# A change to a kernel

A Trainium2 kernel in Tile for eight cores. Each change is traced through the code before it is run; then its result is given, and at the end why.

## The inputs

From the reference program:

~~~python
D_MODEL = 1024
BATCH = 1
SEQ = 512
DEPTH = 2
MLA_HEADS = 8
MLA_NOPE = 64
MLA_ROPE = 32
MLA_V = 64
MLA_QK = MLA_NOPE + MLA_ROPE
MLA_Q_RANK = 256
MLA_KV_RANK = 128
ROPE_THETA = 10000.0
Q_BLOCK = 128
MOBA_HEADS = 8
MOBA_HEAD_DIM = 64
MOBA_W = MOBA_HEADS * MOBA_HEAD_DIM
MOBA_BLOCK = 256
MOBA_TOPK = 3
MOBA_Q_CHUNK = 16
S5_GROUP = 16
S5_GROUPS = D_MODEL // S5_GROUP
S5_STATE = 64
S5_CHUNK = 128
DT_MIN = 1e-3
DT_MAX = 1e-1
D_FF = 4 * D_MODEL
EPS = 1e-6
N_EVEN = (DEPTH + 1) // 2
N_ODD = DEPTH // 2
IN_SIZES = [MLA_Q_RANK, MLA_KV_RANK, MLA_ROPE, MOBA_W, MOBA_W, MOBA_W]
IN_COLS = sum(IN_SIZES)
IN_SPLITS = [int(v) for v in np.cumsum(IN_SIZES)[:-1]]
MIX_WIDTH = MLA_HEADS * MLA_V + MOBA_W
kernel_name = "hybrid_mla_moba_s5_block"
~~~

The reference program's inputs, by name, type and shape, before any split over the cores:

~~~text
x: bfloat16 [1, 512, 1024]
mix_norm_g: bfloat16 [2, 1024]
ffn_norm_g: bfloat16 [2, 1024]
w_in: bfloat16 [1, 1024, 1952]
g_cq: bfloat16 [1, 256]
w_uq: bfloat16 [1, 256, 768]
g_ckv: bfloat16 [1, 128]
w_ukv: bfloat16 [1, 128, 1024]
g_qn_mla: bfloat16 [1, 96]
g_kn_mla: bfloat16 [1, 96]
g_qn_moba: bfloat16 [1, 64]
g_kn_moba: bfloat16 [1, 64]
w_o: bfloat16 [1, 1024, 1024]
lam_re: bfloat16 [1, 64, 64]
lam_im: bfloat16 [1, 64, 64]
log_dt: bfloat16 [1, 64]
b_re: bfloat16 [1, 64, 64, 16]
b_im: bfloat16 [1, 64, 64, 16]
c_re: bfloat16 [1, 64, 16, 64]
c_im: bfloat16 [1, 64, 16, 64]
d_skip: bfloat16 [1, 1024]
w_glu: bfloat16 [1, 1024, 2048]
w_ff1: bfloat16 [2, 1024, 4096]
w_ff2: bfloat16 [2, 4096, 1024]
~~~

## The kernel

This version passes the check below. Parts that the changes do not touch are left out, as marked.

~~~python
import numpy as np
import ml_dtypes
from concourse import mybir
import concourse.bass as bass
AF = mybir.ActivationFunctionType
ALU = mybir.AluOpType
AX = mybir.AxisListType
ET = mybir.EngineType
F32 = mybir.dt.float32
BF = mybir.dt.bfloat16
FH = mybir.dt.float16
ALL = ("core_a", "core_b", "hbm")
EPS = 1e-6
LN_EXP = "natural_log_exp_and_others"
GELU_TANH = "gelu_apprx_tanh_and_others"
def input_shard_spec():
    return {
        "w_uq": (None, None, ALL),
        "w_ukv": (None, None, ALL),
        "w_o": (None, None, ALL),
        "lam_re": (None, ALL, None),
        "lam_im": (None, ALL, None),
        "log_dt": (None, ALL),
        "b_re": (None, ALL, None, None),
        "b_im": (None, ALL, None, None),
# ... lines 26 to 32 stand in the diff
C_KS, C_K8, C_M4, C_ID, C_END = 0, 17, 81, 85, 213
def _constants():
    cf = np.zeros((128, C_END), np.float32)
    inv = (np.float32(10000.0) ** (-np.arange(16, dtype=np.float32) / np.float32(16))).astype(np.float32)
    ang = inv[:, None] * np.arange(512, dtype=np.float32)[None, :]
    c, s = np.cos(ang), np.sin(ang)
    ct = np.concatenate([c, c, -s, s]).astype(np.float32)
    p = np.arange(128)
    cf[:, C_KS:C_K8] = np.concatenate([np.arange(9), np.arange(8)[::-1]])[None, :]
    cf[:, C_K8:C_M4] = 8 * np.arange(64)[None, :]
    cf[:, C_M4:C_ID] = (p[:, None] // 32) == np.arange(4)[None, :]
    cf[:, C_ID:C_END] = np.eye(128)
    cb = np.zeros((128, 640), np.float32)
    cb[:, 0:128] = np.eye(128)
    cb[:, 128:256] = np.where(p[None, :] > p[:, None], -1e30, 0.0)
    cb[:, 256:384] = (p[:, None] % 32) == (p[None, :] % 32)
# ... lines 49 to 65 stand in the diff
            tc.psum_pool(name="ps", bufs=3) as pp:
# ... lines 67 to 73 stand in the diff
            buf("og", [128, 8, 256]), buf("xg0", [128, 8, 256]), buf("rv0", [128, 8, 256]),
            buf("gg", [128, 8, 256]), buf("xg1", [128, 8, 256]), buf("rv1", [128, 8, 256]),
            buf("fo", [128, 8, 2, 128]))
        st0, st1 = buf("st0", [8, 256], F32), buf("st1", [8, 256], F32)
        st2 = buf("st2", [128, 8, 2], F32)
        cg = qp.tile([128, 8, 2, 64], FH, name="cg", bufs=1)
        vg_ = qp.tile([128, 8, 64], FH, name="ckvg", bufs=1)
# ... lines 81 to 85 left out
        def send(dst, src, pat=None, a2a=False):
            sem = cc.sems[sem_i[0]]
            sem_i[0] += 1
            if a2a:
                inc = cc.remote_dma_broadcast_einops(dst, src, remote_sem=sem, rearrange=pat)
            else:
                inc = cc.remote_dma_broadcast_einops(dst, src, remote_sem=sem, repeat=pat)
# ... lines 93 to 99 stand in the diff
        V.memset(junk[:], 0.0)
        cb = wp.tile([128, 640], BF, name="cb")
        cf = wp.tile([128, C_END], F32, name="cf")
        gm = wp.tile([8, 128], BF, name="gm")
        gl = wp.tile([8, 128], BF, name="gl")
# ... lines 105 to 111 stand in the diff
        wuq = wp.tile([128, 2, 96], BF, name="wuq")
        wukv = wp.tile([128, 128], BF, name="wukv")
        Bd = [wp.tile([128, 4, 16], BF, name=f"Bd{i}") for i in range(2)]
        Cn = [wp.tile([128, 2, 64], BF, name=f"Cn{i}") for i in range(2)]
        mg = ins["mix_norm_g"]
# ... lines 117 to 132 stand in the diff
        for j in range(3):
            A.dma_start(out=wh[:, :, 64 * j:64 * j + 64],
                        in_=wi[:, bass.ds(apid * 64 + (416 + 512 * j), 64)].rearrange("(b p) c -> p b c", p=128))
        vpid = V.partition_id()
        G.dma_start(out=gt2[9:10, 0:64], in_=ins["g_qn_moba"][:, :])
        G.dma_start(out=gt2[10:11, 0:64], in_=ins["g_kn_moba"][:, :])
        G.dma_start(out=gt2[4:6, :], in_=ins["g_cq"][0].rearrange("(b p) -> b p", p=128))
        G.dma_start(out=gt2[6:7, :], in_=ins["g_ckv"][:, :])
# ... lines 141 to 154 stand in the diff
        BA = wp.tile([128, 2, 4, 8, 32], BF, name="BA")
        CA = wp.tile([128, 2, 4, 12, 32], BF, name="CA")
        V.memset(eps[:], EPS)
        V.memset(eps2[:], EPS * EPS)
        V.memset(onesf[:], 1.0)
        V.memset(epsf[:], EPS)
# ... lines 161 to 169 left out
        def gc(i):
            return gcol2[:, i:i + 1]
        def rsqrt_act(dst, src, scale=1.0, power=-0.5, bias=None):
            A.activation(dst, src, AF.Ln, bias=eps[0:dst.shape[0], :] if bias is None else bias, scale=scale)
            return A.activation(dst, dst, AF.Exp, scale=power)
        def dummies(n):
            scr = ps([128, 512], name="scr", tag="c")
            for _ in range(n):
                T.matmul(scr[:], lhsT=junk[:, 0:128], rhs=junk[:], start=True, stop=True)
# ... lines 179 to 182 left out
        xg = qp.tile([128, 8, 512], FH, name="xg", bufs=1)
        def x_tile(t):
            xps = ps([128, 8, 128], BF, "xps")
            for b in range(8):
                T.transpose(xps[:, b, :], xr[:, t, b * 128:(b + 1) * 128], identb)
            if t == 0:
                gm_t()
            V.tensor_tensor(xg[:, :, t * 128:(t + 1) * 128], xps[:], gcol[:, 0:8].unsqueeze(2).to_broadcast([128, 8, 128]),
# ... lines 191 to 197 stand in the diff
            V.tensor_scalar(dg[:, t], identb, ms4[:, t:t + 1], None, ALU.mult)
        pid = S.partition_id()
        S.dma_start(out=cso[:], in_=ct_d[:, bass.ds(pid * 64, 64)].rearrange("(k p) f -> p k f", p=32))
        S.dma_start(out=wuq[:], in_=ins["w_uq"][0].rearrange("(b p) c -> p b c", p=128))
        S.dma_start(out=wukv[:], in_=ins["w_ukv"][0])
        S.dma_start(out=CS[64:128, :], in_=ct_d[:, :])
        for i, bn in enumerate(("b_re", "b_im")):
# ... lines 205 to 211 stand in the diff
            for d in range(2):
                S.dma_start(out=Cn[i][:, d, :], in_=ins[cn_][0].rearrange("g o p -> (g o) p"))
        SCs = wp.tile([128, 2, 4, 17], F32, name="SCs")
        SC = wp.tile([128, 2, 4, 64], F32, name="SC")
        rtab = wp.tile([128, 2, 4, 32], F32, name="rtab")
        r8 = wp.tile([128, 4], F32, name="r8")
# ... lines 218 to 232 stand in the diff
        lr, li = gcol[:, 8:12], gcol[:, 12:16]
# ... lines 234 to 285 stand in the diff
            G.tensor_tensor(ak[:, 1], E[:], SCs[:, 0], ALU.mult)
            w = qp.tile([128, 2, 4], F32, name="w", bufs=1)
            nr = qp.tile([128, 4], F32, name="nr", bufs=1)
            G.tensor_scalar(nr[:], ak[:, 0, :, 1], -1.0, None, ALU.add)
            G.tensor_tensor(w[:, 0], nr[:], lr, ALU.mult)
            G.tensor_tensor(t4[:, 0], ak[:, 1, :, 1], li, ALU.mult)
            G.tensor_tensor(w[:, 0], w[:, 0], t4[:, 0], ALU.add)
# ... lines 293 to 303 left out
            G.tensor_tensor(wk[:, 1], wk[:, 1], t8[:, 1], ALU.add)
        def cprod(dst, a_, b_, k, o, G=G):
            sh = [128, 4, k, 16]
            av = [v.unsqueeze(2).to_broadcast(sh) for v in a_]
            bv = [v.unsqueeze(3).to_broadcast(sh) for v in b_]
            t1 = wp.tile([128, 4, 9, 16], F32, name="ct1", tag="ct1", bufs=1)
# ... lines 310 to 322 stand in the diff
                cp = ps([128, 128], BF, "cp", "b")
                T.transpose(cp[:], Cn[i][:].rearrange("p d f -> p (d f)"), identb)
                for g in range(2):
                    p = slice(64 * g, 64 * g + 64)
# ... lines 327 to 339 stand in the diff
                                        BA[:, ri, 2 * q2 + qq, 4 * sh:4 * sh + 4, :].rearrange("p s f -> p (s f)"), identb)
                    A.activation(TT[:, ri, 2 * q2:2 * q2 + 2], tps[:], AF.Copy)
        def tab_DE():
            dm = tp.tile([128, 4], BF, name="dm", bufs=1)
            V.tensor_scalar(dm[:], cf[:, C_M4:C_ID], gc(3), None, ALU.mult)
            dcp = ps([128, 4], name="dcp", tag="b")
# ... lines 346 to 359 left out
        Vt = ap.tile([128, 4, 128], BF, name="Vt")
        cT = qp.tile([128, 3, 64], FH, name="cT", bufs=1)
        kT = qp.tile([32, 64], FH, name="kT", bufs=1)
        rs4 = wp.tile([128, 4], F32, name="rs4")
        wo = wp.tile([128, 8, 128], BF, name="wo")
        w1, w2 = [], []
        for l in range(2):
            w1.append(wp.tile([128, 8, 512], BF, name=f"w1_{l}"))
            w2.append(wp.tile([128, 4, 1024], BF, name=f"w2_{l}"))
        wg = wp.tile([128, 8, 2, 128], BF, name="wg")
        def gate(t, src):
            V.tensor_copy(t, src)
# ... lines 372 to 387 left out
        def moba_qk(hh):
            p = ps([128, 256], name="qkp")
            for b in range(8):
                T.matmul(p[:], lhsT=wh[:, b, 0:128], rhs=xg[:, b, hh * 256:(hh + 1) * 256], start=b == 0, stop=b == 7)
            hBs[hh] = p
# ... lines 393 to 399 left out
        def moba_sq(hh):
            sq = qp.tile([128, 256], BF, name="sqm")
            A.activation(sq[:], hBs[hh][:], AF.Square, scale=0.125)
            return sq
        def moba_ss(hh, sq):
            p = ps([128, 256], name="ssm", tag="c")
            T.matmul(p[:], lhsT=onesb[:, 0:128], rhs=sq[:], start=True, stop=False)
            for t in range(2):
                T.matmul(p[:, t * 128:(t + 1) * 128], lhsT=epsf[:], rhs=dg[:, 2 * hh + t], start=False, stop=t == 1)
            rs = qp.tile([128, 256], F32, name="rsm")
            rsqrt_act(rs[:], p[:], bias=eps2[:])
            return rs
        def moba_n(hh, rs):
            cols = slice(hh * 256, (hh + 1) * 256)
            V.scalar_tensor_tensor(QT[0:64, 1, cols], hBs[hh][0:64], gq[0:64, 1:2], rs[0:64], ALU.mult, ALU.mult)
# ... lines 415 to 421 stand in the diff
                for b in range(8):
                    T.matmul(pc[0:m, j], lhsT=wsh[:, b, o:o + m], rhs=xo[:, b], start=b == 0, stop=b == 7)
            sq = qp.tile([128, 3, 64], BF, name="sqc", bufs=1)
            A.activation(sq[:], pc[:, 0:3], AF.Square)
            kr = qp.tile([32, 2, 64], F32, name="kr", bufs=1)
            V.tensor_tensor(kr[:], pc[0:32, 3:5], cso[:], ALU.mult)
            V.tensor_tensor(kr[:, 0], kr[:, 0], kr[:, 1], ALU.add)
            sp = ps([128, 3, 64], name="spc", tag="b")
# ... lines 430 to 433 left out
            rs = qp.tile([128, 3, 64], F32, name="rsc", bufs=1)
# ... lines 435 to 443 left out
        qks = {}
# ... lines 445 to 452 left out
        def mla_a(hh):
# ... lines 454 to 458 left out
            T.matmul(p[:, 1], lhsT=dup[:], rhs=kg[:, R4, :], start=False, stop=True)
            pv = ps([128, 2, 64], name="pv", tag="b")
            for t in range(2):
                T.matmul(pv[:, t], lhsT=vg_[:].rearrange("p r f -> p (r f)")[:, hh * 256 + t * 128:hh * 256 + (t + 1) * 128],
                         rhs=wukvg[:, 128:192], start=True, stop=True)
# ... lines 464 to 470 stand in the diff
            sp = ps([128, 2, 256], name="ssl", tag="c")
            for i in range(2):
# ... lines 473 to 478 stand in the diff
        on = ap.tile([128, 4, 128], BF, name="on")
        Ps, PTs, rinvs = {}, {}, {}
        def scores(h, i):
            n, k = (i + 1) * 128, (64 if h else 128)
            sp = ps([128, 512], name="sp")
            if i:
                T.matmul(sp[:, 0:i * 128], lhsT=QT[0:k, h, i * 128:n], rhs=KT[0:k, h, 0:i * 128], start=True, stop=True)
            T.matmul(sp[:, i * 128:n], lhsT=QT[0:k, h, i * 128:n], rhs=KT[0:k, h, i * 128:n], start=True, stop=False)
            T.matmul(sp[:, i * 128:n], lhsT=identb, rhs=cb[:, 128:256], start=False, stop=True)
            nm = ap.tile([128, 1], F32, name=f"nm{h}{i}")
            V.tensor_reduce(nm[:], sp[:, 0:n], AX.X, ALU.max, negate=True)
            P = ap.tile([128, 512], BF, name="P", tag="P", bufs=3)
            rsum = ap.tile([128, 1], F32, name=f"rsum{h}{i}")
            A.activation(P[:, 0:n], sp[:, 0:n], AF.Exp, bias=nm[:], accum_out=rsum[:])
            rinv = ap.tile([128, 1], F32, name=f"rinv{h}{i}")
            Ps[h, i], rinvs[h, i] = P, (rinv, rsum)
        def probs_t(h, i, act):
            n = (i + 1) * 128
            P = Ps[h, i]
            ptp = ps([128, 512], BF, "ptp", "c")
            for j in range(i + 1):
                T.transpose(ptp[:, j * 128:(j + 1) * 128], P[:, j * 128:(j + 1) * 128], identb)
            PT = ap.tile([128, 512], BF, name="PT", tag="PT", bufs=3)
            V.reciprocal(rinvs[h, i][0][:], rinvs[h, i][1][:])
            if act:
                A.activation(PT[:, 0:n], ptp[:, 0:n], AF.Copy)
            else:
                V.tensor_copy(PT[:, 0:n], ptp[:, 0:n])
            PTs[h, i] = PT
        def values(h, i):
            po = ps([128, 64], name="po", tag="b")
            for j in range(i + 1):
                T.matmul(po[:], lhsT=PTs[h, i][:, j * 128:(j + 1) * 128], rhs=Vt[:, j, 64 * h:64 * h + 64],
                         start=j == 0, stop=j == i)
            V.tensor_scalar(on[:, i, 64 * h:64 * h + 64], po[:], rinvs[h, i][0][:], None, ALU.mult)
        def attn_out(hh):
            op = ps([128, 256], BF, "op", "b")
            for t in range(2):
                T.transpose(op[:, t * 128:(t + 1) * 128], on[:, 2 * hh + t, :], identb)
            ob = ap.tile([128, 256], BF, name=f"ob{hh}")
            A.activation(ob[:], op[:], AF.Copy)
            send(og[hh][:], ob[:], "R p f -> S p R f")
        xo = qp.tile([128, 8, 64], FH, name="xo", bufs=1)
        dgo = qp.tile([128, 64], F32, name="dgo", bufs=1)
# ... lines 523 to 606 stand in the diff
        def stats_sq(xT_, hh):
            sq = tp.tile([128, 256], BF, name="sq")
            A.activation(sq[:], xT_[:, H(hh)], AF.Square)
            return sq
        def stats_send(sq, dst):
            sp = ps([1, 256], name="ssp", tag="b")
            T.matmul(sp[:], lhsT=ones1[:], rhs=sq[:], start=True, stop=True)
            sr = tp.tile([1, 256], F32, name="sr")
            V.tensor_copy(sr[:], sp[:])
            send(dst[:], sr[:], "R p f -> S (R p) f")
        def stats_row(src):
# ... lines 618 to 634 stand in the diff
            V.tensor_tensor(uT[:, 2 * m2:2 * m2 + 2, :], rl[:], rl[:], ALU.mult)
        def wo_step(hh):
            yp = ps([128, 256], name="yp", tag="b")
            for t in range(2):
                T.matmul(yp[:, t * 128:(t + 1) * 128], lhsT=xc[:, 2 * hh + t, :], rhs=identb, start=t == 0, stop=False)
            for r in range(8):
                T.matmul(yp[:], lhsT=wo[:, r, :], rhs=og[hh][:, r, :], start=False, stop=r == 7)
            pay = tp.tile([128, 256], BF, name="pay0")
            V.tensor_scalar(pay[:], yp[:], gc(1), None, ALU.mult)
            send(xg0[hh][:], pay[:], "R p f -> S p R f")
# ... lines 645 to 697 stand in the diff
                    for sh in range(2):
                        T.matmul(vp[:, ri, q, :], lhsT=TT[:, ri, q, sh, :], rhs=U[:, q, sh, :],
                                 start=sh == 0, stop=sh == 1)
            return U, vp
        def s5b(hh, vp):
            sin = SC[:, 0, :, hh * 32:32 + hh * 32].unsqueeze(1).to_broadcast([128, 2, 4, 32])
# ... lines 704 to 728 left out
        def s5y(hh, U):
# ... lines 730 to 740 left out
            gp = ps([128, 2, 4, 32], name="s5g", tag="b")
# ... lines 742 to 746 left out
        def gg_send(hh, gp):
            gt = tp.tile([128, 256], BF, name="gt")
            V.tensor_copy(gt[:], gp[:].rearrange("p a b c -> p (a b c)"))
            send(gg[hh][:], gt[:], "R p f -> S p R f")
        def glu_mm(hh):
            vg = ps([128, 2, 256], name="glu")
            for t in (1, 0):
                for r in range(8):
                    T.matmul(vg[:, t, :], lhsT=wg[:, r, t, :], rhs=gg[hh][:, r, :], start=r == 0, stop=r == 7)
            th = tp.tile([128, 256], F32, name="th", bufs=1)
            A.activation(th[:], vg[:, 1, :], AF.Tanh, scale=0.5)
            return vg, th
# ... lines 759 to 770 stand in the diff
            sp = ps([128, 2], name="ssp2", tag="b")
            for j in range(2):
                T.matmul(sp[:, j:j + 1], lhsT=sq[:, j * 128:(j + 1) * 128], rhs=ones1[:], start=True, stop=True)
# ... lines 774 to 780 stand in the diff
                         rhs=w2[1][:, m, dh * 512:(dh + 1) * 512], start=m == 0, stop=m == 3)
# ... lines 782 to 860 stand in the diff
        s5c(1, sc, U)
        gp = s5y(1, U)
        gg_send(1, gp)
        glu_stats(0)
        u0, p0 = new_u(), new_part()
        for m2 in range(2):
            ff1(1, xg1[0], u0, m2)
        vg, th = glu_mm(1)
        glu_out(1, vg, th)
# ... lines 870 to 888 stand in the diff
~~~

## The check

Each version is built for the chip and then run in the instruction-level simulator with its race detector on. The run must end, and the outputs must be finite and agree with the reference within bounds. A version can fail by a data race, a semaphore race, a deadlock, NaN or inf, wrong values, a read of memory that it has not written, or a refusal by the build. The simulator fills memory that was never written with NaN and refuses most reads of bytes that still belong to an earlier tile. Tile gives a tile its slot at its first write; tiles of one tag take their slots in the order in which the code first writes them, while other ready work may be reordered; a deadlock over slots is found when the kernel is built.

## Change 1, to the kernel above

~~~diff
--- before.py
+++ after.py
@@ -26,7 +26,6 @@
         "c_re": (None, ALL, None, None),
         "c_im": (None, ALL, None, None),
         "d_skip": (None, ALL),
-        "ffn_norm_g": (None, ALL),
         "w_ff1": (None, None, ALL),
         "w_ff2": (None, ALL, None),
     }
@@ -49,17 +48,18 @@
     cb[0:96, 384:512] = 1.0
     cb[0:32, 576:608] = np.eye(32)
     cb[0:32, 608:640] = np.eye(32)
-    return cf, cb.astype(ml_dtypes.bfloat16), ct
+    return cf, cb.astype(ml_dtypes.bfloat16), ct, np.eye(128).astype(ml_dtypes.bfloat16)
 def kernel(tc, ins, outs):
     nc = tc.nc
     MAN = {ET.PE, ET.Activation, ET.DVE, ET.Pool}
     V, A, G, T, S = nc.vector, nc.scalar, nc.gpsimd, nc.tensor, nc.sync
     out = outs[0][0]
     x = ins["x"][0]
-    cf_np, cb_np, ct_np = _constants()
+    cf_np, cb_np, ct_np, id_np = _constants()
     cf_d = nc.inline_tensor(cf_np, name="constf")
     cb_d = nc.inline_tensor(cb_np, name="constb")
     ct_d = nc.inline_tensor(ct_np, name="constt")
+    id_d = nc.inline_tensor(id_np, name="consti")
     def preload(name):
         tc.keep_in_program_order(A.preload_act_table_set(name))
     with tc.sbuf_pool(name="wts", bufs=1) as wp, tc.sbuf_pool(name="act", bufs=1) as ap, \
@@ -67,7 +67,7 @@
         qpool = tc.sbuf_pool(name="early", bufs=2)
         qp = qpool.__enter__()
         def ps(shape, dt=F32, name="ps", tag="a"):
-            return pp.tile(shape, dt, tag=tag, name=name, bufs=2 if tag == "c" else 3)
+            return pp.tile(shape, dt, tag=tag, name=name, bufs=4 if tag == "a" else 2)
         def buf(name, shape, dt=BF):
             return [ap.tile(shape, dt, name=f"{name}{h}") for h in range(2)]
         og, xg0, rv0, gg, xg1, rv1, fo = (
@@ -93,7 +93,6 @@
             cc.wait_inc(sem, inc, acquire=[dst])
         man = tc.manual_schedule(engines=MAN)
         man.__enter__()
-        preload(LN_EXP)
         xr = qp.tile([128, 4, 1024], BF, name="xr", bufs=1)
         xc = wp.tile([128, 4, 128], BF, name="xc")
         junk = wp.tile([128, 512], BF, name="junk")
@@ -105,7 +104,7 @@
         ldt = wp.tile([4, 2], BF, name="ldt")
         gt2 = wp.tile([32, 128], BF, name="gt2")
         gt3 = wp.tile([32, 128], BF, name="gt3")
-        CS = wp.tile([128, 512], F32, name="CS")
+        CS = qp.tile([128, 512], F32, name="CS", bufs=1)
         cso = wp.tile([32, 2, 64], F32, name="cso")
         wsh = qp.tile([128, 8, 448], BF, name="wsh", bufs=1)
         wh = qp.tile([128, 8, 192], BF, name="wh", bufs=1)
@@ -117,16 +116,23 @@
         wi = ins["w_in"][0]
         wi_sh = wi[:, 0:416].rearrange("(b p) c -> p b c", p=128)
         xt = x.rearrange("(t p) c -> p t c", p=128)
-        for t in range(4):
+        idn = wp.tile([128, 128], BF, name="idn")
+        identb = idn[:]
+        preload(LN_EXP)
+        S.dma_start(out=xr[:, 0], in_=xt[:, 0])
+        S.dma_start(out=idn[:], in_=id_d[:, :])
+        A.dma_start(out=gm[:], in_=mg[0].rearrange("(b p) -> b p", p=128))
+        S.dma_start(out=xr[:, 1], in_=xt[:, 1])
+        A.dma_start(out=ldt[:], in_=ins["log_dt"][0].rearrange("(q g) -> q g", g=2))
+        S.dma_start(out=gl[0:4, :], in_=ins["lam_re"][0].rearrange("(q g) p -> q (g p)", g=2))
+        S.dma_start(out=gl[4:8, :], in_=ins["lam_im"][0].rearrange("(q g) p -> q (g p)", g=2))
+        for t in range(2, 4):
             S.dma_start(out=xr[:, t], in_=xt[:, t])
-        A.dma_start(out=gm[:], in_=mg[0].rearrange("(b p) -> b p", p=128))
-        A.dma_start(out=cb[:], in_=cb_d[:, :])
-        A.dma_start(out=cf[:, 0:C_ID], in_=cf_d[:, 0:C_ID])
-        G.dma_start(out=ldt[:], in_=ins["log_dt"][0].rearrange("(q g) -> q g", g=2))
-        G.dma_start(out=gl[0:4, :], in_=ins["lam_re"][0].rearrange("(q g) p -> q (g p)", g=2))
-        G.dma_start(out=gl[4:8, :], in_=ins["lam_im"][0].rearrange("(q g) p -> q (g p)", g=2))
+        G.dma_start(out=cf[:, 0:C_ID], in_=cf_d[:, 0:C_ID])
+        G.dma_start(out=cb[:], in_=cb_d[:, :])
         V.memset(gt2[:], 0.0)
         V.memset(gt3[:], 0.0)
+        V.memset(CS[0:64, :], 1.0)
         for g in range(2):
             S.dma_start(out=wsh[:, 4 * g:4 * g + 4, 0:416], in_=wi_sh[:, 4 * g:4 * g + 4, :])
         apid = A.partition_id()
@@ -141,14 +147,13 @@
         for r, nm in ((7, "g_qn_mla"), (8, "g_kn_mla")):
             G.dma_start(out=gt2[r:r + 1, 0:96], in_=ins[nm][:, :])
             G.dma_start(out=gt2[r:r + 1, 96:128], in_=ins[nm][:, 64:96])
-        identb = cb[:, 0:128]
         identf = cf[:, C_ID:C_END]
         idh = wp.tile([128, 128], FH, name="idh")
         id4 = wp.tile([4, 4], F32, name="id4")
         eps = wp.tile([128, 1], F32, name="eps")
         eps2 = wp.tile([128, 1], F32, name="eps2")
-        onesf = wp.tile([128, 128], F32, name="onesf")
-        epsf = wp.tile([128, 128], F32, name="epsf")
+        onesf = qp.tile([128, 128], F32, name="onesf", bufs=1)
+        epsf = qp.tile([128, 128], F32, name="epsf", bufs=1)
         onesb = wp.tile([128, 384], BF, name="onesb")
         ones1 = wp.tile([128, 1], BF, name="ones1")
         ones8 = wp.tile([8, 128], F32, name="ones8")
@@ -191,7 +196,7 @@
                             ALU.mult)
         ms4 = wp.tile([128, 4], F32, name="ms4")
         dg = qp.tile([128, 4, 128], F32, name="dg", bufs=1)
-        jx = ap.tile([128, 1024], BF, name="jx", tag="P2", bufs=1)
+        jx = qp.tile([128, 1024], BF, name="jx", bufs=1)
         def x_ms(t):
             A.activation(jx[:], xr[:, t], AF.Square, scale=1.0 / 32, accum_out=ms4[:, t:t + 1])
         def x_dg(t):
@@ -205,7 +210,8 @@
             S.dma_start(out=Bd[i][:], in_=ins[bn][0].rearrange("(q g) p i -> (g p) q i", g=2))
         S.dma_start(out=cf[:, C_ID:C_END], in_=cf_d[:, C_ID:C_END])
         S.dma_start(out=gt3[0:1, :], in_=mg[1:2, bass.ds(pid * 128, 128)])
-        S.dma_start(out=gt3[1:3, :], in_=ins["ffn_norm_g"][:, :])
+        S.dma_start(out=gt3[1:2, :], in_=ins["ffn_norm_g"][0:1, bass.ds(pid * 128, 128)])
+        S.dma_start(out=gt3[8:16, :], in_=ins["ffn_norm_g"][1].rearrange("(b p) -> b p", p=128))
         S.dma_start(out=gt3[3:4, :], in_=ins["d_skip"][:, :])
         S.dma_start(out=xc[:], in_=x[:, bass.ds(pid * 128, 128)].rearrange("(t p) c -> p t c", p=128))
         for i, cn_ in enumerate(("c_re", "c_im")):
@@ -218,15 +224,12 @@
         E = wp.tile([128, 4, 17], F32, name="E")
         I2P, MAGIC = float(np.float32(1.0 / (2 * np.pi))), 12582912.0
         def angles(E_, pool, n, k, nm):
-            ph = pool.tile([128, 4, n], F32, name="ph" + nm, bufs=1)
             u = pool.tile([128, 2, 4, n], F32, name="u" + nm, bufs=1)
             m = pool.tile([128, 2, 4, n], F32, name="m" + nm, bufs=1)
-            E_.tensor_tensor(ph[:], aw[:, 1].unsqueeze(2).to_broadcast([128, 4, n]),
+            E_.tensor_tensor(u[:, 0], aw2[:].unsqueeze(2).to_broadcast([128, 4, n]),
                              k.unsqueeze(1).to_broadcast([128, 4, n]), ALU.mult)
-            E_.tensor_scalar(u[:, 0], ph[:], I2P, None, ALU.mult)
-            E_.tensor_scalar(u[:, 1], ph[:], I2P, 0.25, ALU.mult, ALU.add)
-            E_.tensor_scalar(m[:], u[:], MAGIC, None, ALU.add)
-            E_.tensor_scalar(m[:], m[:], MAGIC, None, ALU.subtract)
+            E_.tensor_scalar(u[:, 1], u[:, 0], 0.25, None, ALU.add)
+            E_.tensor_scalar(m[:], u[:], MAGIC, MAGIC, ALU.add, ALU.subtract)
             E_.tensor_tensor(u[:], u[:], m[:], ALU.subtract)
             return u
         dtx = qp.tile([4, 2, 64], F32, name="dtx", bufs=1)
@@ -234,52 +237,48 @@
         den = qp.tile([128, 4], F32, name="den", bufs=1)
         t4 = qp.tile([128, 2, 4], F32, name="t4", bufs=1)
         aw = wp.tile([128, 2, 4], F32, name="aw")
-        dummies(6)
+        aw2 = wp.tile([128, 4], F32, name="aw2")
+        dummies(4)
         x_tile(0)
+        V.tensor_copy(id4[:], identb[0:4, 0:4])
+        V.tensor_copy(idh[:], identb)
         x_ms(0)
+        A.activation(dtx[:], ldt[:].unsqueeze(2).to_broadcast([4, 2, 64]), AF.Exp)
         dummies(1)
         x_tile(1)
         x_ms(1)
-        dummies(1)
-        x_tile(2)
-        x_ms(2)
-        dummies(1)
-        x_tile(3)
-        A.activation(dtx[:], ldt[:].unsqueeze(2).to_broadcast([4, 2, 64]), AF.Exp)
-        x_ms(3)
-        V.tensor_copy(id4[:], identb[0:4, 0:4])
         glp = ps([128, 8], BF, "glp", "b")
         T.transpose(glp[:], gl[:], identb[0:8, 0:8])
         dps = ps([128, 4], name="dps", tag="b")
         T.matmul(dps[:], lhsT=dtx[:].rearrange("q g p -> q (g p)"), rhs=id4[:], start=True, stop=True)
-        for t in range(3):
-            x_dg(t)
+        x_tile(2)
+        x_ms(2)
         V.tensor_copy(gcol[:, 8:16], glp[:])
         V.tensor_tensor(aw[:, 0], lr, dps[:], ALU.mult)
         V.tensor_tensor(aw[:, 1], li, dps[:], ALU.mult)
-        x_dg(3)
+        V.tensor_scalar(aw2[:], aw[:, 1], I2P, None, ALU.mult)
         G.tensor_tensor(E[:], aw[:, 0].unsqueeze(2).to_broadcast([128, 4, 17]),
                         cf[:, C_KS:C_K8].unsqueeze(1).to_broadcast([128, 4, 17]), ALU.mult)
         us = angles(G, qp, 17, cf[:, C_KS:C_K8], "s")
         for g in range(2):
             G.tensor_copy(wsh[:, :, 416 + 16 * g:432 + 16 * g], wsh[:, :, 400 - 16 * g:416 - 16 * g])
+        dummies(1)
+        x_tile(3)
+        x_ms(3)
         A.activation(E[:], E[:], AF.Exp)
         A.activation(r8[:], aw[:, 0], AF.Exp, scale=8.0)
         preload("trig_and_small")
         A.activation(SCs[:], us[:], AF.Sin, scale=6.283185)
         preload(LN_EXP)
-        G.memset(BA[:], 0.0)
-        G.memset(CA[:], 0.0)
+        G.tensor_tensor(den[:], lr, lr, ALU.mult)
+        G.tensor_tensor(t4[:, 0], li, li, ALU.mult)
+        G.tensor_tensor(den[:], den[:], t4[:, 0], ALU.add)
         TT = wp.tile([128, 2, 4, 2, 128], BF, name="TT")
         DE = wp.tile([128, 4, 256], BF, name="DE")
         ak = wp.tile([128, 2, 4, 17], F32, name="ak")
         wk = wp.tile([128, 2, 4, 8], F32, name="wk")
         Cd = wp.tile([128, 3, 4, 16], F32, name="Cd")
         def tab_small():
-            G.tensor_tensor(den[:], lr, lr, ALU.mult)
-            G.tensor_tensor(t4[:, 0], li, li, ALU.mult)
-            G.tensor_tensor(den[:], den[:], t4[:, 0], ALU.add)
-            V.reciprocal(den[:], den[:])
             G.tensor_copy(rtab[:], r8[:].unsqueeze(1).unsqueeze(3).to_broadcast([128, 2, 4, 32]))
             G.memset(rtab[:, :, :, 0:1], 0.0)
             G.tensor_tensor(ak[:, 0], E[:], SCs[:, 1], ALU.mult)
@@ -310,13 +309,13 @@
             t2 = wp.tile([128, 4, 9, 16], F32, name="ct2", tag="ct2", bufs=1)
             t1, t2 = [t[:].rearrange("p q k f -> p (q k f)")[:, 0:64 * k]
                       .rearrange("p (q k f) -> p q k f", k=k, f=16) for t in (t1, t2)]
-            G.tensor_tensor(t1, av[0], bv[0], ALU.mult)
-            G.tensor_tensor(t2, av[1], bv[1], ALU.mult)
+            ops = [lambda: G.tensor_tensor(t1, av[0], bv[0], ALU.mult), lambda: G.tensor_tensor(t2, av[1], bv[1], ALU.mult)]
             for g in range(2):
                 p = slice(64 * g, 64 * g + 64)
-                G.tensor_tensor(dst(g), t1[p], t2[p], o)
+                ops.append(lambda g=g, p=p: G.tensor_tensor(dst(g), t1[p], t2[p], o))
+            return ops
         def tab_B(ri):
-            cprod(lambda g: BA[64 * g:64 * g + 64, ri, :, :, 16 * g:16 * g + 16],
+            return cprod(lambda g: BA[64 * g:64 * g + 64, ri, :, :, 16 * g:16 * g + 16],
                   [Bd[ri][:], Bd[1 - ri][:]], [wk[:, 0], wk[:, 1]], 8, ALU.add if ri else ALU.subtract)
         def tab_Cd():
             for i in range(2):
@@ -327,13 +326,16 @@
                     V.tensor_copy(Cd[p, i], cp[p, :].rearrange("p (q g o) -> p q g o", g=2, o=16)[:, :, g, :])
             V.tensor_scalar(Cd[:, 2], Cd[:, 1], -1.0, None, ALU.mult)
         def tab_C(ri, eng):
-            cprod(lambda g: CA[64 * g:64 * g + 64, ri, :, 3:12, 16 * g:16 * g + 16],
+            return cprod(lambda g: CA[64 * g:64 * g + 64, ri, :, 3:12, 16 * g:16 * g + 16],
                   [Cd[:, 2 if ri else 0], Cd[:, 0 if ri else 1]], [ak[:, 0, :, 0:9], ak[:, 1, :, 0:9]], 9, ALU.subtract,
                   eng)
-        def tab_TT():
-            for ri in range(2):
+        def run(ops):
+            for o in ops:
+                o()
+        def tab_TT(ri):
+            if True:
                 for q2 in range(2):
-                    tps = ps([128, 2, 2, 128], BF, "tps", "b")
+                    tps = ps([128, 2, 2, 128], BF, "tps", "c")
                     for qq in range(2):
                         for sh in range(2):
                             T.transpose(tps[:, qq, sh, :],
@@ -415,7 +417,7 @@
             V.tensor_tensor(KT[0:64, 1, cols], hBs[hh][64:128], rs[64:128], ALU.mult)
         def moba_vt(hh, p):
             for t in range(2):
-                A.activation(Vt[:, 2 * hh + t, 64:128], p[:, t], AF.Copy, scale=rs4[:, 2 * hh + t:2 * hh + t + 1])
+                V.tensor_scalar(Vt[:, 2 * hh + t, 64:128], p[:, t], rs4[:, 2 * hh + t:2 * hh + t + 1], None, ALU.mult)
         def own_a():
             pc = ps([128, 5, 64], name="pc")
             for j, o, m in ((0, 0, 128), (1, 128, 128), (2, 256, 128), (3, 384, 32), (4, 416, 32)):
@@ -464,7 +466,7 @@
             sq = qp.tile([128, 2, 256], BF, name="sql")
             A.activation(sq[:], p[:], AF.Square, scale=float(96 ** -0.5))
             V.tensor_tensor(QT[:, 0, hh * 256:(hh + 1) * 256], p[:, 0], CS[:, hh * 256:(hh + 1) * 256], ALU.mult)
-            A.activation(Vt[:, 2 * hh:2 * hh + 2, 0:64], pv[:], AF.Copy)
+            V.tensor_copy(Vt[:, 2 * hh:2 * hh + 2, 0:64], pv[:])
             qks[hh] = p, sq
         def mla_b(hh):
             p, sq = qks[hh]
@@ -473,6 +475,9 @@
                 T.matmul(sp[:, i], lhsT=cb[:, 384:512], rhs=sq[:, i], start=True, stop=True)
             rs = qp.tile([128, 2, 256], F32, name="rsl")
             rsqrt_act(rs[:], sp[:])
+            qks[hh] = p, rs
+        def mla_c(hh):
+            p, rs = qks[hh]
             q = QT[:, 0, hh * 256:(hh + 1) * 256]
             V.tensor_tensor(q, q, rs[:, 0], ALU.mult)
             V.tensor_tensor(KT[:, 0, hh * 256:(hh + 1) * 256], p[:, 1], rs[:, 1], ALU.mult)
@@ -523,84 +528,91 @@
         gq = wp.tile([128, 2], F32, name="gq")
         wuqg = wp.tile([128, 2, 128], FH, name="wuqg")
         wukvg = wp.tile([128, 192], FH, name="wukvg")
+        dup = wp.tile([32, 128], FH, name="dup")
         V.memset(wukvg[:, 64:128], 0.0)
-        dup = wp.tile([32, 128], FH, name="dup")
         V.tensor_copy(xo[:], xg[:, :, bass.ds(vpid * 64, 64)])
+        for t in range(4):
+            x_dg(t)
         V.tensor_copy(dgo[:], dg[:].rearrange("p t f -> p (t f)")[:, bass.ds(vpid * 64, 64)])
-        V.memset(CS[0:64, :], 1.0)
         V.tensor_copy(dup[:], cb[0:32, 512:640])
-        dummies(4)
+        dummies(5)
         own_a()
         load_wo()
         load_ffn(0, cT[0:1, 2, 0:1])
+        u8 = angles(G, wp, 64, cf[:, C_K8:C_M4], "8")
+        rsqrt_act(rs4[:], ms4[:])
         moba_qk(0)
         vp0 = moba_v(0)
-        gps2 = ps([128, 32], BF, "gps2", "b")
+        sq0 = moba_sq(0)
+        moba_qk(1)
+        gps2 = ps([128, 32], BF, "gps2", "c")
         T.transpose(gps2[:], gt2[:], identb[0:32, 0:32])
         V.tensor_copy(gcol2[:, 4:16], gps2[:, 4:16])
         V.scalar_tensor_tensor(gq[:, 0:1], gc(7), float(96 ** -0.5), gc(8), ALU.mult, ALU.mult)
         V.scalar_tensor_tensor(gq[:, 1:2], gc(9), float(64 ** -0.5), gc(10), ALU.mult, ALU.mult)
-        sq = moba_sq(0)
-        rsm0 = moba_ss(0, sq)
-        moba_qk(1)
+        rsm0 = moba_ss(0, sq0)
         mla_w()
+        sq1 = moba_sq(1)
         vp1 = moba_v(1)
-        rsqrt_act(rs4[:], ms4[:])
         moba_n(0, rsm0)
-        sq = moba_sq(1)
         moba_vt(0, vp0)
-        rsm1 = moba_ss(1, sq)
+        rsm1 = moba_ss(1, sq1)
         scores(1, 0)
+        V.reciprocal(den[:], den[:])
+        tab_small()
+        G.memset(BA[:], 0.0)
+        run(tab_B(0))
         mla_a(0)
-        scores(1, 1)
         moba_n(1, rsm1)
         moba_vt(1, vp1)
+        scores(1, 1)
         mla_b(0)
+        mla_a(1)
         probs_t(1, 0, False)
-        tab_small()
-        u8 = angles(G, wp, 64, cf[:, C_K8:C_M4], "8")
-        mla_a(1)
+        mla_b(1)
         probs_t(1, 1, False)
+        mla_c(0)
+        values(1, 0)
         scores(0, 0)
-        mla_b(1)
-        values(1, 0)
+        values(1, 1)
         scores(0, 1)
-        values(1, 1)
+        dummies(1)
         probs_t(0, 0, False)
+        scores(1, 2)
+        mla_c(1)
+        probs_t(0, 1, False)
+        values(0, 0)
         qpool.__exit__(None, None, None)
         tpool = tc.sbuf_pool(name="late", bufs=2)
         tp = tpool.__enter__()
-        dummies(1)
-        scores(1, 2)
-        probs_t(0, 1, True)
-        values(0, 0)
+        scores(0, 2)
         values(0, 1)
         attn_out(0)
-        tab_B(0)
+        run(tab_B(1))
+        probs_t(1, 2, False)
+        scores(1, 3)
         dummies(1)
-        scores(0, 2)
-        probs_t(1, 2, False)
-        dummies(1)
-        scores(1, 3)
+        probs_t(0, 2, True)
         values(1, 2)
-        probs_t(0, 2, False)
+        scores(0, 3)
+        values(0, 2)
+        tab_TT(0)
+        gf = wp.tile([128, 8], F32, name="gf")
         gps3 = ps([128, 32], BF, "gps3", "b")
         T.transpose(gps3[:], gt3[:], identb[0:32, 0:32])
         V.tensor_copy(gcol2[:, 0:4], gps3[:, 0:4])
+        V.tensor_copy(gf[:], gps3[:, 8:16])
         dummies(1)
-        scores(0, 3)
-        values(0, 2)
         probs_t(1, 3, True)
-        dummies(1)
+        probs_t(0, 3, False)
         values(1, 3)
-        probs_t(0, 3, True)
         values(0, 3)
         attn_out(1)
         x1 = tp.tile([128, 512], F32, name="x1", bufs=1)
         x2 = tp.tile([128, 512], F32, name="x2", bufs=1)
         x3 = tp.tile([128, 512], F32, name="x3", bufs=1)
         Hs = tp.tile([128, 2, 4, 65], BF, name="Hs", bufs=1)
-        G.memset(Hs[:, :, :, 0:1], 0.0)
+        V.memset(Hs[:, :, :, 0:1], 0.0)
         Gst = [tp.tile([128, 2, 4, 32], F32, name=f"Gst{h}", bufs=1) for h in range(2)]
         def H(hh):
             return slice(hh * 256, (hh + 1) * 256)
@@ -618,17 +630,18 @@
             bp = ps([128, 256], name="bp", tag="b")
             T.matmul(bp[:], lhsT=ones8[:], rhs=src[:], start=True, stop=True)
             return bp
-        def fold(rv):
-            sp = ps([128, 256], name="fsum", tag="b")
+        def fold(rv, res):
+            sp = ps([128, 256], name="fsum")
+            res(sp)
             for r in range(8):
-                T.matmul(sp[:], lhsT=identb, rhs=rv[:, r, :], start=r == 0, stop=r == 7)
+                T.matmul(sp[:], lhsT=identb, rhs=rv[:, r, :], start=False, stop=r == 7)
             return sp
         def ff1(l, xg, uT, m2):
             up = ps([128, 2, 256], name="up")
             for mm in range(2):
                 m = 2 * m2 + mm
                 for r in range(8):
-                    T.matmul(up[:, mm, :], lhsT=w1[l][:, r, m * 128:(m + 1) * 128], rhs=xg[:, r, :],
+                    T.matmul(up[:, mm, :], lhsT=(w1g if l else w1[0])[:, r, m * 128:(m + 1) * 128], rhs=xg[:, r, :],
                              start=r == 0, stop=r == 7)
             rl = tp.tile([128, 2, 256], BF, name="rl")
             A.activation(rl[:], up[:], AF.Relu)
@@ -645,53 +658,56 @@
             sq = tp.tile([128, 256], BF, name="sq")
             A.activation(sq[:], yp[:], AF.Square)
             A.activation(x1[:, H(hh)], yp[:], AF.Copy)
-            stats_send(sq, st0[hh])
+            return sq
         rinv0 = [None, None]
         def ms_row0(hh):
             bp = stats_row(st0[hh])
             row = tp.tile([128, 256], F32, name="row0")
-            V.tensor_scalar(row[:], bp[:], 1.0 / 1024, EPS, ALU.mult, ALU.add)
-            V.reciprocal(row[:], row[:])
+            rsqrt_act(row[:], bp[:], scale=1.0 / 1024, power=-1.0)
             rinv0[hh] = row
-        def ff2a(uT, part, b2):
+        def ff2a(hh, uT, part, b2):
             pp_ = ps([128, 2, 256], name="f2p", tag="c")
             for bb in range(2):
                 b = 2 * b2 + bb
                 for m in range(4):
                     T.matmul(pp_[:, bb, :], lhsT=w2[0][:, m, b * 128:(b + 1) * 128], rhs=uT[:, m, :],
                              start=m == 0, stop=m == 3)
-            if b2 % 2:
-                V.tensor_copy(part[:, 2 * b2:2 * b2 + 2, :], pp_[:])
-            else:
-                A.activation(part[:, 2 * b2:2 * b2 + 2, :], pp_[:], AF.Copy)
+            V.tensor_tensor(part[:, 2 * b2:2 * b2 + 2, :], pp_[:], rinv0[hh][:].unsqueeze(1).to_broadcast([128, 2, 256]),
+                            ALU.mult)
         def new_u():
             return tp.tile([128, 4, 256], BF, name="uT", tag="uT")
         def new_part():
             return tp.tile([128, 8, 256], BF, name="part", tag="part")
         def reduce0(hh):
-            sp = fold(rv0[hh])
-            d = tp.tile([128, 256], F32, name="d0")
-            V.tensor_tensor(d[:], sp[:], rinv0[hh][:], ALU.mult)
-            V.tensor_tensor(x2[:, H(hh)], d[:], x1[:, H(hh)], ALU.add)
-            return stats_sq(x2, hh)
+            sp = fold(rv0[hh], lambda p: T.matmul(p[:], lhsT=identf, rhs=x1[:, H(hh)], start=True, stop=False))
+            sq = tp.tile([128, 256], BF, name="sq")
+            A.activation(sq[:], sp[:], AF.Square)
+            hs = tp.tile([128, 8, 32], BF, name="hs")
+            V.tensor_scalar(hs[:].rearrange("p s c -> p c s"), sp[:].rearrange("p (c s) -> p c s", s=8), gc(0), None, ALU.mult)
+            A.activation(x2[:, H(hh)], sp[:], AF.Copy)
+            return sq, hs
         def s5_norm(hh):
-            bp = stats_row(st1[hh])
-            row = tp.tile([128, 256], F32, name="row")
+            bp = ps([128, 2, 32], name="bp1", tag="b")
+            for s4 in range(4):
+                T.matmul(bp[32 * s4:32 * s4 + 32], lhsT=ones8[:, 0:32],
+                         rhs=st1[hh][:].rearrange("r (c h f) -> r f h c", h=2, f=4)[:, s4], start=True, stop=True,
+                         tile_position=(0, 32 * s4))
+            row = tp.tile([128, 2, 32], F32, name="row")
             rsqrt_act(row[:], bp[:], scale=1.0 / 1024)
             preload(GELU_TANH)
             return row
-        def s5a(hh, row):
-            hs = tp.tile([128, 8, 32], BF, name="hs")
-            V.scalar_tensor_tensor(hs[:].rearrange("p s c -> p c s"), x2[:, H(hh)].rearrange("p (c s) -> p c s", s=8),
-                                   gc(0), row[:].rearrange("p (c s) -> p c s", s=8), ALU.mult, ALU.mult)
+        def s5u(hs):
             up = ps([128, 4, 64], name="s5u", tag="b")
             for q in range(4):
                 for s4 in range(4):
                     T.matmul(up[32 * s4:32 * s4 + 32, q, :], lhsT=identb[:, 32 * q:32 * q + 32],
                              rhs=hs[:].rearrange("p (h f) c -> p f h c", f=4)[:, s4], start=True, stop=True,
                              tile_position=(0, 32 * s4))
+            return up
+        def s5a(hh, up, row):
             U = tp.tile([128, 4, 2, 32], BF, name="U")
-            V.tensor_copy(U[:].rearrange("p q h c -> p q (h c)"), up[:])
+            V.tensor_tensor(U[:], up[:].rearrange("p q (h c) -> p q h c", h=2), row[:].unsqueeze(1).to_broadcast([128, 4, 2, 32]),
+                            ALU.mult)
             vp = ps([128, 2, 4, 32], name="s5v", tag="c")
             for ri in range(2):
                 for q in range(4):
@@ -759,12 +775,11 @@
         def glu_out(hh, vg, th):
             z = tp.tile([128, 256], F32, name="z", bufs=1)
             V.scalar_tensor_tensor(z[:], th[:], 1.0, vg[:, 0, :], ALU.add, ALU.mult)
-            V.scalar_tensor_tensor(x3[:, H(hh)].rearrange("p (c s) -> p c s", s=8),
-                                   z[:].rearrange("p (s c) -> p c s", s=8), 0.5,
-                                   x2[:, H(hh)].rearrange("p (c s) -> p c s", s=8), ALU.mult, ALU.add)
             pay = tp.tile([128, 256], BF, name="pay1")
-            V.tensor_scalar(pay[:], x3[:, H(hh)], gc(2), None, ALU.mult)
+            zr, xr_ = z[:].rearrange("p (s c) -> p c s", s=8), x2[:, H(hh)].rearrange("p (c s) -> p c s", s=8)
+            V.scalar_tensor_tensor(pay[:].rearrange("p (c s) -> p c s", s=8), zr, 0.5, xr_, ALU.mult, ALU.add)
             send(xg1[hh][:], pay[:], "R p f -> S p R f")
+            V.scalar_tensor_tensor(x3[:, H(hh)].rearrange("p (c s) -> p c s", s=8), zr, 0.5, xr_, ALU.mult, ALU.add)
         def glu_stats(hh):
             sq = tp.tile([128, 256], BF, name="sq2")
             A.activation(sq[:], x3[:, H(hh)], AF.Square)
@@ -774,7 +789,7 @@
             sr = tp.tile([128, 2], F32, name="sr2")
             V.tensor_copy(sr[:], sp[:])
             send(st2[hh][:], sr[:], "R p f -> S p R f")
-        def ff2b(uT, part, j, dh):
+        def ff2b(uT, part, j, dh, rs):
             pp_ = ps([128, 512], name="f2q", tag="c")
             for m in range(4):
                 T.matmul(pp_[:], lhsT=uT[:, m, j * 128:(j + 1) * 128],
@@ -782,79 +797,81 @@
             dst = part[:].rearrange("p s (j c) -> p s j c", j=2)[:, 4 * dh:4 * dh + 4, j, :]
             src = pp_[:].rearrange("p (s c) -> p s c", s=4)
             if dh:
-                V.tensor_copy(dst, src)
+                V.tensor_scalar(dst, src, rs[:, j:j + 1], None, ALU.mult)
             else:
-                A.activation(dst, src, AF.Copy)
+                A.activation(dst, src, AF.Copy, scale=rs[:, j:j + 1])
         def res_prep(hh):
             rs = tp.tile([128, 2], F32, name="rs2")
             V.tensor_reduce(rs[:], st2[hh][:].rearrange("p r j -> p j r"), AX.X, ALU.add)
             V.tensor_scalar(rs[:], rs[:], 1.0 / 1024, EPS, ALU.mult, ALU.add)
             V.reciprocal(rs[:], rs[:])
-            xp = ps([128, 2, 128], name="xp", tag="b")
-            for j in range(2):
-                T.transpose(xp[:, j, :], x3[:, hh * 256 + j * 128:hh * 256 + (j + 1) * 128], identf)
-            xk = tp.tile([128, 2, 128], F32, name="xk")
-            A.activation(xk[:], xp[:], AF.Copy)
-            return rs, xk
-        def final(hh, rs, xk):
-            sp = fold(rv1[hh])
+            return rs
+        def final(hh):
+            def res(p):
+                for j in range(2):
+                    T.matmul(p[:, j * 128:(j + 1) * 128], lhsT=x3[:, hh * 256 + j * 128:hh * 256 + (j + 1) * 128], rhs=identf,
+                             start=j == 0, stop=False)
+            sp = fold(rv1[hh], res)
             fin = tp.tile([128, 2, 128], BF, name="fin")
-            for j in range(2):
-                V.scalar_tensor_tensor(fin[:, j, :], sp[:, j * 128:(j + 1) * 128], rs[:, j:j + 1], xk[:, j, :],
-                                       ALU.mult, ALU.add)
+            V.tensor_copy(fin[:], sp[:].rearrange("p (j c) -> p j c", j=2))
             send(fo[hh][:], fin[:], "R p j c -> S p R j c")
             ov = out[hh * 256:(hh + 1) * 256, :].rearrange("(j p) (r c) -> p j r c", p=128, c=128)
             for j in range(2):
                 (S if j else A).dma_start(out=ov[:, j], in_=fo[hh][:, :, j, :])
         cr = tp.tile([128, 2, 4], F32, name="cr", bufs=1)
+        w1g = tp.tile([128, 8, 512], FH, name="w1g", bufs=1)
         preload("trig_and_small")
         A.activation(SC[:], u8[:], AF.Sin, scale=6.283185)
         preload(LN_EXP)
-        wo_step(0)
+        c0, c1 = tab_C(0, G), tab_C(1, G)
+        sq0 = wo_step(0)
         tab_Cd()
-        wo_step(1)
-        tab_B(1)
-        tab_C(0, G)
+        c0[0]()
+        sq1 = wo_step(1)
+        u0, p0 = new_u(), new_part()
+        u1, p1 = new_u(), new_part()
+        ff1(0, xg0[0], u0, 0)
+        stats_send(sq0, st0[0])
+        stats_send(sq1, st0[1])
         load_ffn(1, x1[0:1, 0:1])
-        gate(wg[0:1, 0, 0, 0:1], x1[0:1, 0:1])
-        gate(wg[0:1, 0, 1, 0:1], x1[0:1, 0:1])
         for t in range(2):
+            gate(wg[0:1, 0, t, 0:1], x1[0:1, 0:1])
             S.dma_start(out=wg[:, :, t, :],
                         in_=ins["w_glu"][0][:, bass.ds(pid * 128 + 1024 * t, 128)].rearrange("(b p) c -> p b c", p=128))
-        u0, p0 = new_u(), new_part()
-        for m2 in range(2):
-            ff1(0, xg0[0], u0, m2)
+        run(c0[1:])
+        run(c1)
+        ff1(0, xg0[0], u0, 1)
         ms_row0(0)
-        tab_TT()
-        tab_C(1, V)
-        ff2a(u0, p0, 0)
-        ff2a(u0, p0, 1)
+        tab_TT(1)
         ms_row0(1)
-        ff2a(u0, p0, 2)
-        ff2a(u0, p0, 3)
+        ff1(0, xg0[1], u1, 0)
+        for b2 in range(4):
+            ff2a(0, u0, p0, b2)
         send(rv0[0][:], p0[:], "R p S f -> S p R f", a2a=True)
-        u1, p1 = new_u(), new_part()
-        for m2 in range(2):
-            ff1(0, xg0[1], u1, m2)
-        sq = reduce0(0)
-        ff2a(u1, p1, 0)
-        ff2a(u1, p1, 1)
+        ff1(0, xg0[1], u1, 1)
+        tab_DE()
+        for b in range(8):
+            V.tensor_scalar(w1g[:, b, :], w1[1][:, b, :], gf[:, b:b + 1], None, ALU.mult)
+        for b2 in range(2):
+            ff2a(1, u1, p1, b2)
+        sq, hs = reduce0(0)
+        ff2a(1, u1, p1, 2)
         stats_send(sq, st1[0])
-        ff2a(u1, p1, 2)
-        ff2a(u1, p1, 3)
+        up = s5u(hs)
+        ff2a(1, u1, p1, 3)
         send(rv0[1][:], p1[:], "R p S f -> S p R f", a2a=True)
         row = s5_norm(0)
-        U, vp = s5a(0, row)
-        tab_DE()
+        U, vp = s5a(0, up, row)
         sc = s5b(0, vp)
         s5c(0, sc, U)
-        sq = reduce0(1)
         gp = s5y(0, U)
         preload(LN_EXP)
+        gg_send(0, gp)
+        sq, hs = reduce0(1)
         stats_send(sq, st1[1])
-        gg_send(0, gp)
+        up = s5u(hs)
         row = s5_norm(1)
-        U, vp = s5a(1, row)
+        U, vp = s5a(1, up, row)
         sc = s5b(1, vp)
         vg, th = glu_mm(0)
         glu_out(0, vg, th)
@@ -870,19 +887,19 @@
         r0 = res_prep(0)
         for j in range(2):
             for dh in range(2):
-                ff2b(u0, p0, j, dh)
+                ff2b(u0, p0, j, dh, r0)
         send(rv1[0][:], p0[:], "R p S f -> S p R f", a2a=True)
         glu_stats(1)
         u1, p1 = new_u(), new_part()
         for m2 in range(2):
             ff1(1, xg1[1], u1, m2)
         r1 = res_prep(1)
-        final(0, *r0)
+        final(0)
         for j in range(2):
             for dh in range(2):
-                ff2b(u1, p1, j, dh)
+                ff2b(u1, p1, j, dh, r1)
         send(rv1[1][:], p1[:], "R p S f -> S p R f", a2a=True)
-        final(1, *r1)
+        final(1)
         man.__exit__(None, None, None)
         cctx.__exit__(None, None, None)
         tpool.__exit__(None, None, None)
~~~

### Trace

1. The hunks, in order.
 - The spec drops `ffn_norm_g`, so each core holds all of it. `id_d` and `idn` are added, and `identb` now views `idn`.
 - PSUM tags become a=4, b=2, c=2. Input loads are reordered.
 - CS, onesf, epsf and jx move to pool "early". gt3 gets rows 1 and 8:16.
 - `angles` uses `aw2`. The x_tile/x_ms order changes. `G.memset(BA)` and `G.memset(CA)` leave the prologue. den's sums move earlier.
 - `cprod` returns a list of lambdas. `tab_TT(ri)` moves to tag c. `moba_vt` and the first Vt copy go to V. `mla_b` splits into `mla_b` and `mla_c`. The attention schedule is rearranged.
 - `fold` takes a residual. `ff2a` scales by rinv0. `s5u`, `bp1`, `gf` and `w1g` are new. `ff2b` scales by rs. The late schedule is rearranged.

2. PSUM budget: 4+2+2 = 8 banks, as 3+3+2 was. Does tag a stick? Its printed order is pc, qkp0, qkp1, sp(1,0), p of mla_a(0), sp(1,1), p of mla_a(1), sp(0,0) and so on, with the `moba_v` tiles possibly among them (their tag is left out). Counting them as tag a, sp(1,0) is sixth and has qkp0 released before it, last read by `moba_n(0, rsm0)`, which stands earlier. Before mla_a(0) vp0 is freed too, by `moba_vt(0, vp0)`; before sp(1,1) qkp1, by `moba_n(1, rsm1)`; before mla_a(1) vp1, by `moba_vt(1, vp1)`; before sp(0,1) mla_a(0)'s p, by `mla_c(0)`; before sp(0,2) mla_a(1)'s p, by `mla_c(1)`. Every release precedes its waiter.

3. Does tag b at two slots stick? glp and dps are read by the V copies and products after x_tile(2), which uses tag a. Later `up = s5u(hs)` holds one slot while bp1 takes the other; ssp was already copied out in `stats_send`. `s5a` reads up before `s5y` takes s5g. If `moba_v` uses b, vp0 and vp1 fill it, and `pv` of mla_a(0) follows `moba_vt(0, vp0)`. What `mla_w` takes is left out. The printed lines show no cycle.

4. P and PT have three slots. P order: (1,0),(1,1),(0,0),(0,1),(1,2),(0,2),(1,3),(0,3). The fourth waits on probs_t(1,0), the sixth on probs_t(0,0), the eighth on probs_t(1,2); all are earlier. PT's fourth waits on values(1,0), its seventh on values(0,1), its eighth on values(1,2); all are earlier too.

5. Are scores(0,0) fed normalized data? `mla_c(0)` rewrites QT and KT columns 0:256 first, and scores(0,2) follows `mla_c(1)`. Yes.

6. Gains of the second FFN: `pay1` no longer carries gc(2). `w1g[:, b]` is w1[1][:, b] times gf[:, b], and gf comes from gt3 rows 8:16, the eight 128-wide pieces of `ffn_norm_g[1]`. Row block b of w1 meets xg1 block r=b. Gain row 1 comes from `ffn_norm_g[0:1, bass.ds(pid * 128, 128)]`, the core's own piece. The values agree.

7. Accumulation in `final`: the j=0 residual has start, j=1 has none. The Trainium skill's PSUM page states that `first_mm` clears the written bits of the whole 2 KiB bank over the written quadrants, so j=1's columns overwrite and the eight fold matmuls add. x3 as lhsT against identf gives token-by-feature, the layout of rv1. In `reduce0` the residual covers all 256 columns with start. Both are sound.

8. Is the deferred row scale consistent? bp1 places s4 at partitions 32*s4, with `"r (c h f) -> r f h c"`. U's partitions are also 32*s4 and its free order is h, c, so row and up match. rinv0 is set by `ms_row0(0)` and `ms_row0(1)` before ff2a(0) and ff2a(1), and relu squared takes power -1.0. Matches.

9. `cprod` tiles: `c0, c1 = tab_C(0, G), tab_C(1, G)` names two ct1 tiles of a one-slot tag before either is written. Slots come at first write: c0[0] writes the first, `run(c0[1:])` writes its partner and reads both, and only then does `run(c1)` write. tab_B(1) is finished far earlier. The loop lambdas bind g and p by default. No cycle.

10. The removed pair of memsets: who writes BA and CA now? BA has `G.memset(BA[:], 0.0)` just before `run(tab_B(0))`, then tab_B fills the blocks, so `tab_TT` transposes whole rows of defined bytes. For CA, [128, 2, 4, 12, 32] BF, no memset appears among the added lines. Its writer is `CA[64 * g:64 * g + 64, ri, :, 3:12, 16 * g:16 * g + 16]`. With g=0, partitions 0:64 get columns 0:16; with g=1, partitions 64:128 get columns 16:32. Per partition, ri and q, 9*16 = 144 of 12*32 = 384 elements are written. Entries 0:3 and the opposite half of each entry have no writer.

11. Could another line write the rest of CA? The diff removes the old zeroing and leaves omitted lines unchanged; the printed code names CA's writes only in `tab_C`. CA lies in "wts", opened first and held throughout, so no earlier tile supplies zeros there.

12. Are those bytes read? The readers of CA stand in left-out lines (346-359 of tab_DE, 730-740 of s5y). The shape shows the intent: the g blocks form a block-diagonal operand over 128 partitions with 32 outputs, as BA's rows are, and entries 0:3 lie before the k=0 entry. Such an operand only works with its zeros present; a matmul over 128 partitions and 32 columns takes in the unwritten half. NaN times anything would also reach y and the output.

13. Remaining places: CS rows 0:64 by memset and 64:128 by DMA, used inside "early". `V.memset(Hs...)` precedes the scan. den's reciprocal stands on V before `tab_small`, after G's sums. w1g in fp16 against bf16 xg1 is a mix of two 2-byte types, as wh against xg. All compute operands added on GpSimd are SBUF.

14. Weighing: slots, layouts and scales hold where printed. The lost zeroing of CA is certain on every schedule. It should be met when the tables from CA are first consumed, tab_DE or s5y(0), as a read of never-written bytes; the NaN fill would make it show as NaN if the read itself is not reported. The forecast is the unwritten read.

Verdict before the run: it reads memory that it has not written, or goes out of bounds (chance of passing: 7 in 100).

### Result

The version read memory that it had not written, or went out of bounds.

~~~text
concourse.bass_interp.WorkerFailure: Worker process crashed during simulation: 1 (exit code 1), 2 (exit code 1), 3 (exit code 1), 4 (exit code 1), 5 (exit code 1), 6 (exit code 1), 7 (exit code 1), 8 (exit code 1)
Worker 1 raised RuntimeError: Attempt to read data for sbuf tensor CA_198 (id: 60) accessed memory that's partially uninitialized
(The other workers' errors are in this exception's `raised`, and on stderr.)
~~~

## Trying a fix

Steps 10 and 12 found this fault. All eight workers crash, and worker 1 names `CA_198`, sbuf tensor id 60, as partially uninitialized: change 1 deleted `G.memset(CA[:], 0.0)` with no replacement. Zeroing must precede `tab_C`; Pool beside `tab_B(0)` keeps it out of the prologue.

~~~diff
--- before.py
+++ after.py
@@ -563,4 +563,5 @@
         G.memset(BA[:], 0.0)
         run(tab_B(0))
+        G.memset(CA[:], 0.0)
         mla_a(0)
         moba_n(1, rsm1)
~~~

The memset covers all of CA, and both `tab_C` lists come much later in the code, so Tile orders their writes after it, their blocks land over zeros and every later read finds defined bytes. CA already has its place in the pool "wts", so no space is added. The risk left is a second fault behind the first crash: a wrong value or a race in the new late schedule. The trace found none in the printed lines, which makes a pass likely. Chance of passing: 86 in 100.

The patched version passed the check.

The run confirms that clearing CA before `tab_C` writes it is enough for the check; the patched version was not run on a chip. The patch cures the fault: it restores the zeros that the bytes outside the blocks held before the change. That the readers of CA need zeros there, and not merely defined bytes, is inferred from the block layout, since those readers stand in left-out lines. It gives up no hunk except the deletion of that one line. The memset now stands in Pool's queue between `run(tab_B(0))` and `run(tab_B(1))`. Beside `G.memset(BA[:], 0.0)` it should serve too, since that place also precedes both `tab_C` lists on Pool.

## Why change 1 failed

The deciding rule is the check's own: the simulator refuses most reads of SBUF that was never written, here one of CA. Before the change, `G.memset(CA[:], 0.0)` in the prologue defined the bytes that the blocks of `tab_C` leave out.

On a chip (not run) the unwritten bytes would hold whatever SBUF held before and would likely enter the S5 products as wrong values.

The trace in hindsight. The forecast was right. Steps 10 and 11 decided it, and both hold. Step 12 rested on a guess about left-out readers; the message confirms that CA is read across unwritten bytes, though not by which instruction. Step 2 assumed a tag for `moba_v` and for the `p` of `mla_a`, whose allocations are left out, and step 3 left `mla_w` open; the build reached simulation and the patched version passed, so those slot doubts close. Step 2's "printed order" leaves out the four `xps` tiles of tag a that come before pc; each is read inside its own `x_tile`, so the conclusion stands. The pass also shows that no second fault that the check reports was hidden behind the first.

To carry over. When a change moves or removes a paired clearing of block-structured buffers, check each buffer for its own remaining memset, and count the elements its partial writers cover against its full shape.
